# A change to a kernel

A Trainium2 kernel in raw Bass. Each change is traced through the code before it is run; then its result is given, and at the end why.

## The inputs

From the reference program:

~~~python
D_MODEL = 1024
BATCH = 1
SEQ = 256
DEPTH = 2
CHUNK = 64
HG_HEADS = 4
HG_DK = 128
HG_W = HG_HEADS * HG_DK
RET_HEADS = 4
RET_DK = 128
RET_DV = 256
RET_QK = RET_HEADS * RET_DK
RET_V = RET_HEADS * RET_DV
ML_HEADS = 4
ML_DK = 128
ML_DV = 256
ML_QK = ML_HEADS * ML_DK
ML_V = ML_HEADS * ML_DV
CONV_W = 4
D_FF = 4 * D_MODEL
EPS = 1e-6
GATE_CAP = 15.0
ROPE_BASE = 10000.0
N_EVEN = (DEPTH + 1) // 2
N_ODD = DEPTH // 2
EVEN_IN = 4 * HG_W + 2 * RET_QK + 2 * RET_V
EVEN_OUT = HG_W + RET_V
ODD_IN = 2 * ML_QK + 2 * ML_V + 2 * ML_HEADS
DEPTH_2 = 1
DN_HEADS = 4
DN_HEAD_DIM = 128
DN_WIDTH = DN_HEADS * DN_HEAD_DIM
DN_CONV = 4
DN_CHUNK = 64
MB_HEADS = 8
MB_HEAD_DIM = 64
MB_WIDTH = MB_HEADS * MB_HEAD_DIM
MB_BLOCK = 256
MB_TOPK = 3
MB_QCHUNK = 32
N_BRANCH = 2
IN_COLS = 4 * DN_WIDTH + 2 * DN_HEADS + 4 * MB_WIDTH + N_BRANCH * D_MODEL
NORM_EPS = 1e-6
_drawn_inputs = setup_inputs
def setup_inputs(seed=0):
    out = dict(first_inputs(seed))
    for name, value in second_inputs(seed + 1).items():
        if name != "x":
            out[name + "_2"] = value
    return out
def setup_inputs(seed=0):
    import zlib
    import numpy as np
    out = dict(_drawn_inputs(seed))
    spreads = {}
    factors = {'hg_lower_bound': 2.918,
     'od_conv_b': 7.428,
     'g_pre_2': 8.0,
     'g_post_2': 8.0,
     'a_log_2': 5.963,
     'dn_norm_g_2': 8.0}
    for name, (base, spread) in spreads.items():
        noise = np.random.default_rng([zlib.crc32(name.encode()), seed]).standard_normal(out[name].shape)
        drawn = base * np.exp(spread * noise) if base else spread * noise
        out[name] = jnp.asarray(drawn.astype(out[name].dtype))
    for name, factor in factors.items():
        out[name] = (out[name] * factor).astype(out[name].dtype)
    return out
~~~

## The kernel

This version passes the check below. Parts that the changes do not touch are left out, as marked.

~~~python
from contextlib import ExitStack
import numpy as np
import concourse.bass as bass
import concourse.mybir as mybir
from concourse.alu_op_type import AluOpType as ALU
F32 = mybir.dt.float32
F32R = mybir.dt.float32r
BF16 = mybir.dt.bfloat16
ACT = mybir.ActivationFunctionType
AX = mybir.AxisListType.X
P = 128
T = 256
TT = T // P
D = 1024
DC = D // P
EPS = 1e-6
H = 4
# ... lines 18 to 23 left out
def plan_tiles():
# ... lines 25 to 31 left out
    def rows(name, w, r0, n):
# ... lines 33 to 41 left out
    rows("ev_out", "ev_w_out", 0, 1536)
    def mlp(l):
        feature_major(f"up{l}_0", f"mlp_w1_{l}", 0)
        for i in range(8):
# ... lines 46 to 50 left out
            rows(f"down{l}_{i}", f"mlp_w2_{l}", 512 * i, 512)
    mlp(0)
    for i, name in enumerate(["mq", "mk", "mv0", "mv1", "mo0", "mo1"]):
        (feature_major if i < 2 else token_major)(name, "od_w_in", 512 * i)
    rows("od_out", "od_w_out", 0, 1024)
    mlp(1)
    feature_major("dk", "w_in", 512)
    feature_major("dq", "w_in", 0)
    token_major("dz", "w_in", 1536)
    feature_major("dv", "w_in", 1024)
    feature_major("bq", "w_in", 2056)
    feature_major("bk", "w_in", 2056 + 512)
    token_major("bv", "w_in", 2056 + 1024)
    token_major("bz", "w_in", 2056 + 1536)
    for i in range(2):
        token_major(f"gd{i}", "w_in", 4104 + 512 * i)
    rows("dn_out", "w_proj_dn", 0, 512)
    for i in range(2):
        token_major(f"gm{i}", "w_in", 4104 + 1024 + 512 * i)
    rows("mb_out", "w_proj_mb", 0, 512)
    rows("out", "w_out", 0, 1024)
    return tiles
TILES = plan_tiles()
# ... lines 74 to 92 left out
def plan_lin():
    g = ["*n0a", "*n0b", "hf", "hq", "hi", "rq", "rk", "rv0", "rv1", "hg", "rg0", "rg1", "*y0a", "*y0b", "*y0c"]
    def mlp(l):
        out = [f"*n{l}c", f"*n{l}d", f"up{l}_0"]
        for i in range(8):
            if i < 7:
                out.append(f"up{l}_{i + 1}")
            if ada_summed(l, i):
# ... lines 101 to 109 stand in the diff
_LIN = plan_lin()
LIN = {name.lstrip("*"): n for n, name in enumerate(_LIN)}
SPECIAL = {name[1:]: n for n, name in enumerate([g for g in _LIN if g[0] == "*"])}
def level_masks():
    s, t = np.arange(P)[:, None], np.arange(P)[None, :]
# ... lines 115 to 118 left out
def constants():
    f = np.float32
    s, t = np.arange(P)[:, None], np.arange(P)[None, :]
    ident = np.eye(P, dtype=f)
# ... lines 123 to 127 left out
    table = {"ident": ident, "ones": ones, "causal": causal, "block": block, "reset": reset}
    dk = 128
    w = np.arange(T)[None, :] - np.arange(P)[:, None]
    decay = [np.where(w >= 0, np.exp(np.log1p(-2.0 ** (-5 - h)) * np.maximum(w, 0)) * dk ** -0.5, 0.0) for h in range(H)]
    half = dk // 2
# ... lines 133 to 139 left out
    at, out = 0, {}
# ... lines 141 to 147 left out
COLS = [("n0g", 8), ("n0m", 8), ("n1g", 8), ("n1m", 8), ("gpre", 8), ("hlb", 12), ("hgn", 1), ("retn", 2), ("mln", 2),
        ("dnn", 1), ("convw", 32), ("convb", 8), ("convd", 48), ("bshift", 8), ("bscale", 8), ("c", 8),
        ("wg1", 64), ("wg2", 64), ("gateb", 2), ("alog", 1), ("dtb", 1)]
COL = {}
_at = 0
for _k, _w in COLS:
    COL[_k] = _at
# ... lines 155 to 167 stand in the diff
            ghg=10752, rv=11776, gret=13824, even=15872, y=0, pt=3072, junk=4608)
def build(nc, weights, cols, rows, const, const_even, masks, x_in, out, stop=None):
    with ExitStack() as ctx:
        def sb(name, shape, dt=F32):
            return ctx.enter_context(nc.sbuf_tensor(name, shape, dt))
        def sem(name):
            return ctx.enter_context(nc.semaphore(name))
        raw = sb("raw", [P, RAW, TILE])
        w_hi = sb("w_hi", [P, SPLIT, TILE], F32R)
        w_lo = sb("w_lo", [P, SPLIT, TILE], F32R)
        x = sb("x", [P, TT, D])
        h_hi = sb("h_hi", [P, 12, T], F32R)
        h_lo = sb("h_lo", [P, 12, T], F32R)
        f_hi = sb("f_hi", [P, 2, 4, T], F32R)
        f_lo = sb("f_lo", [P, 2, 4, T], F32R)
        rowbuf = sb("rowbuf", [P, D])
        ada_acc = sb("ada_acc", [P, 2, 512])
        colbuf = sb("colbuf", [P, NCOL])
# ... lines 186 to 197 stand in the diff
            return cst[0:rows_, C_AT[name][0]:C_AT[name][1]]
        ident, ones = const_of("ident"), const_of("ones")
        def ev(name, n=1024, off=0):
            return arena[:, E_AT[name] + off:E_AT[name] + off + n]
# ... lines 202 to 214 left out
        lin_special = sem("lin_special")
# ... lines 216 to 220 left out
        sd_ready = sem("sd_ready")
        xn_ready = sem("xn_ready")
        ht_hi = sem("ht_hi")
        f_hi_ready = sem("f_hi_ready")
# ... lines 225 to 230 stand in the diff
        abs_ready = sem("abs_ready")
        exp_ready = sem("exp_ready")
        rows_ready = sem("rows_ready")
        conv_ready = sem("conv_ready")
# ... lines 235 to 281 left out
            def after(s, n=1):
                seen[s.name] = seen.get(s.name, 0) + n
                eng.wait_ge(s, seen[s.name])
            return after
        def filled(eng, name):
            if name in SPECIAL:
                eng.wait_ge(lin_special, SPECIAL[name] + 1)
            else:
                eng.wait_ge(tile_used, ORDINAL[LAST[name]])
        def pair(name):
            return lin[LIN[name] % 2]
        def freed(name):
            return lin_free[LIN[name] % 2]
        def read_out(eng, name):
            eng.wait_ge(freed(name), LIN[name] // 2 + 1)
# ... lines 297 to 322 left out
        def _(pool):
# ... lines 324 to 326 left out
            for i in range({"even": 1, "mlp0": 2, "odd": 3, "mlp1": 4}.get(stop, 6)):
# ... lines 328 to 348 left out
                pool.dma_start(rowbuf[:, :], rows[i:i + 1, :].to_broadcast([P, D])).then_inc(s_row, 16)
        @block.tensor
        def _(pe):
            after = counter(pe)
            late = []
            def open_pair(name):
                g = LIN[name]
                if g >= 2:
                    pe.wait_ge(lin_free[g % 2], g // 2)
# ... lines 358 to 361 left out
            def passes(dst, st_hi, st_lo, mv_hi, mv_lo, first, last):
                pe.matmul(dst, st_hi, mv_hi, start=first, stop=False)
                pe.matmul(dst, st_hi, mv_lo, start=False, stop=False)
                return pe.matmul(dst, st_lo, mv_hi, start=False, stop=last)
# ... lines 366 to 412 left out
            def transposes(names, src, first=0):
                for i, name in enumerate(names):
# ... lines 415 to 419 left out
                    mm.then_inc(lin_special, 1)
                late.extend((first + 4 * i, name) for i, name in enumerate(names))
            def norm_in(names):
                for t in range(TT):
                    after(xn_ready)
                    for i, name in enumerate(names):
# ... lines 426 to 431 left out
                        if t == TT - 1:
                            mm.then_inc(lin_special, 1)
                late.extend((4 * i, name) for i, name in enumerate(names))
            def chunk(k):
                while late and k >= late[0][0]:
                    read_out(pe, late.pop(0)[1])
                return h_hi[:, k, :], h_lo[:, k, :]
# ... lines 439 to 454 left out
            def ada_sum(name):
# ... lines 456 to 460 left out
                mm.then_inc(lin_special, 1)
            pe.wait_ge(s_small, 32)
            norm_in(["n0a", "n0b"])
            def level_scores(l):
# ... lines 465 to 471 left out
                if l == 0:
                    read_out(pe, "hq")
# ... lines 474 to 503 left out
            read_out(pe, "hi")
# ... lines 505 to 521 left out
            read_out(pe, "rv0")
            read_out(pe, "rv1")
            def causal_pt(base):
                return lambda h, s, t: arena[:, base + h * 384 + (s + t) * P:base + h * 384 + (s + t + 1) * P]
            head_outputs(acc, 256, causal_pt(E_AT["pt"]), lambda h, s: ev("rv", 256, s * 1024 + h * 256)).then_inc(o_done, 1)
# ... lines 527 to 530 left out
                transposes(["y0c"], y_even, 8)
            accumulate_rows("ev_out", chunk, True, True, {1: lambda: transposes(["y0b"], y_even, 4), 2: last_heads})
            if not stages("mlp0"):
                return
            norm_in(["n0c", "n0d"])
# ... lines 536 to 557 stand in the diff
            def to_columns(which, base=O_AT["rows"]):
                for i, w in enumerate(which):
                    for t in range(TT):
                        at = (i * TT + t) * H
                        mm = pe.transpose(acc[:, at:at + H], row(w, base)[:, t * P:(t + 1) * P], ident[0:H, 0:H])
                mm.then_inc(cols_done, 1)
            def to_all_partitions(name, w, t0=0, n=T, base=O_AT["rows"]):
                open_pair(name)
                for h in range(H):
                    sel = ident[0:H, h:h + 1].to_broadcast([H, P])
                    mm = pe.matmul(pair(name)[:, h * n:(h + 1) * n], sel, row(w, base)[:, t0:t0 + n], start=True, stop=True)
# ... lines 569 to 577 stand in the diff
            to_columns((7, 9))
            project_token_major("mv1", (1,))
            to_all_partitions("mrow", 8)
            after(silu_ready, 2)
            after(cols_read)
            for h in range(H):
                k, q = (arena[:, O_AT[n] + h * T:O_AT[n] + (h + 1) * T] for n in "kq")
# ... lines 585 to 587 left out
            project_token_major("mo0")
            after(pt_ready)
            read_out(pe, "mv0")
            read_out(pe, "mv1")
            pt = causal_pt(O_AT["pt"])
            head_outputs(acc, 256, pt, lambda h, s: arena[:, O_AT["v"] + s * 1024 + h * 256:O_AT["v"] + s * 1024 + (h + 1) * 256])\
                .then_inc(o_done, 1)
            open_pair("mden")
            for t in range(TT):
                for h in range(H):
                    for s in range(t + 1):
                        mm = pe.matmul(pair("mden")[:, t * H + h:t * H + h + 1], pt(h, s, t), ones[:, 0:1], start=(s == 0), stop=(s == t))
            mm.then_inc(lin_special, 1)
            project_token_major("mo1", (0,))
# ... lines 602 to 604 left out
            transposes(["y1a"], y_odd)
            project_token_major("mo1", (1,))
            def last_heads():
                after(o_used)
                transposes(["y1b"], y_odd, 4)
            accumulate_rows("od_out", chunk, True, True, {1: last_heads})
# ... lines 611 to 616 left out
            def at(name, n=P, off=0):
                return arena[:, S_AT[name] + off:S_AT[name] + off + n]
            def srow(i):
                return row(i, S_AT["rows"])
            def fill(name, half):
                (project_feature_major if name in ("dk", "dq", "dv", "bq", "bk") else project_token_major)(name, (half,))
# ... lines 623 to 627 left out
            def inverse_lengths(name):
                open_pair(name)
                after(diag_ready)
                for i in range(8):
                    mm = pe.matmul(pair(name)[:, i * P:(i + 1) * P], ones, at("dia", P, i * P), start=True, stop=True)
# ... lines 633 to 641 stand in the diff
            project_token_major("dz")
            fill("dv", 0)
            after(cols_read)
            sum_squares("sqq")
            fill("dv", 1)
            inverse_lengths("dqn")
            after(erow_ready)
            after(cols_read)
            to_columns((7, 8, 4, 3, 0), S_AT["rows"])
            to_all_partitions("dbeta", 0, base=S_AT["rows"])
            to_all_partitions("drow", 7, base=S_AT["rows"])
# ... lines 653 to 659 left out
            def head_transposes(name, src):
                open_pair(name)
                for t in range(TT):
                    for h in range(H):
                        i = t * H + h
                        mm = pe.transpose(pair(name)[:, i * P:(i + 1) * P], at(src, P, h * T + t * P), ident)
                mm.then_inc(lin_special, 1)
            head_transposes("dkt", "k")
            fill("bq", 0)
            to_all_partitions("deg", 3, P, P, base=S_AT["rows"])
            fill("bq", 1)
            after(silu_ready, 3)
            head_transposes("dvt", "v")
            fillers = [(n, i) for n in ("bk", "bv", "bz", "gd0") for i in range(2)]
# ... lines 674 to 676 left out
            for i in range(8):
                mm = pe.transpose(acc[:, i * P:(i + 1) * P], at("Y", P, i * P), ident)
# ... lines 679 to 700 left out
            open_pair("gate")
            for i in range(2):
                mm = pe.matmul(pair("gate")[:, i * 512:(i + 1) * 512], ones, ada_acc[:, i, :], start=True, stop=True)
            mm.then_inc(lin_special, 1)
            after(inv_ready, 2)
            after(kbg_ready)
            read_out(pe, "dvt")
# ... lines 708 to 751 left out
            for g in range(3):
# ... lines 753 to 755 left out
                mm.then_inc(lin_special, 1)
# ... lines 757 to 766 left out
            mm.then_inc(lin_special, 1)
# ... lines 768 to 795 left out
        def _(act):
# ... lines 797 to 799 left out
            def link(ins):
                steps[0] += 1
                ins.then_inc(act_step, 1)
                act.wait_ge(act_step, steps[0])
            def split_until(n):
                for j in range(split_next[0], min(n, n_tiles)):
# ... lines 806 to 811 left out
                    act.copy(w_hi[:, o % SPLIT, :], raw[:, j % RAW, :]).then_inc(hi_done, 1)
# ... lines 813 to 836 left out
            def to_h(names, gain, bias=None, dst=h_hi, first=0):
                for i, name in enumerate(names):
                    filled(act, name)
                    for c in range(4):
                        k = first + 4 * i + c
                        ins = act.activation(dst[:, k, :], pair(name)[:, c * T:(c + 1) * T], ACT.Identity,
                                             scale=gain(k), bias=0.0 if bias is None else bias(k))
                        if c % 2 == 1:
                            ins.then_inc(ht_hi, 1)
            def head_squares(width, junk):
                for i in range(TT * H):
                    ins = act.activation(arena[:, junk + i * width:junk + (i + 1) * width], acc[:, i * width:(i + 1) * width], ACT.Square,
# ... lines 849 to 852 left out
            def mlp(l):
                for i in range(8):
                    ahead(f"up{l}_{i}")
                    name = f"up{l}_{i}"
                    filled(act, name)
# ... lines 858 to 860 left out
                    act.activation(r, pair(name)[:, :], ACT.Relu).then_inc(freed(name), 1)
                    read_out(act, name)
# ... lines 863 to 869 left out
            act.dma_start(cst[:, P:C_W], const[:, P:C_W]).then_inc(s_const, 16)
            for t in range(TT):
                act.wait_ge(x_loaded[t], 16)
                squares_in(t)
# ... lines 874 to 879 stand in the diff
            filled(act, "hf")
            act.activation(ev("Z0"), pair("hf")[:, :], ACT.Sigmoid).then_inc(freed("hf"), 1)
            ahead("hq")
            filled(act, "hq")
            act.activation(ev("qs"), pair("hq")[:, :], ACT.Silu).then_inc(freed("hq"), 1)
# ... lines 885 to 887 left out
            filled(act, "hi")
            act.copy(ev("vhg"), pair("hi")[:, :]).then_inc(freed("hi"), 1)
# ... lines 890 to 892 left out
            def swap_halves(name):
                ahead(name)
                filled(act, name)
                if name == "rk":
                    act.wait_ge(rope_ready, 1)
                act.copy(arena[0:64, E_AT["ghg"]:E_AT["ghg"] + 1024], pair(name)[64:128, :])
                act.copy(arena[64:128, E_AT["ghg"]:E_AT["ghg"] + 1024], pair(name)[0:64, :]).then_inc(swap_ready, 1)
            def copy_out(name, dst, func=ACT.Copy):
                ahead(name)
                filled(act, name)
                act.activation(dst.rearrange("p (t c) -> p t c", t=TT) if len(dst.shape) == 2 else dst,
                               pair(name)[:, :].rearrange("p (t c) -> p t c", t=TT), func).then_inc(freed(name), 1)
# ... lines 905 to 922 left out
            head_squares(128, E_AT["junk"])
            split_until(LAST["rg1"] + 1)
            def y_gain(k):
                return col("hgn") if k < 4 else col("retn", k % 2)
            to_h(["y0a"], y_gain)
            after(o_done)
            head_squares(256, E_AT["junk"])
# ... lines 930 to 932 left out
            to_h(["y0c"], y_gain, first=8)
            residual("ev_out", stages("mlp0"))
            if not stages("mlp0"):
                return
# ... lines 937 to 947 stand in the diff
                after(conv_ready)
                silu(dst, bias)
            def silu(dst, bias=None):
                for b in range(4):
                    d = arena[:, dst + b * T:dst + (b + 1) * T]
                    ins = act.activation(d, d, ACT.Silu, bias=0.0 if bias is None else col(bias[0], bias[1] + b))
# ... lines 954 to 960 stand in the diff
            conv_silu(O_AT["q"], ("convb", 0))
            copy_out("mk", arena[:, O_AT["pre"] + 1024:O_AT["pre"] + 2048])
# ... lines 963 to 969 stand in the diff
            split_until(LAST["mk"] + 3)
            copy_out("mv0", odd_half("v", 0))
            conv_silu(O_AT["k"], ("convb", 4))
            split_until(LAST["mv0"] + 3)
            act.wait_ge(cols_read, 1)
            act.activation(stat[:, 72:80], stat[:, 64:72], ACT.Exp).then_inc(exp_ready, 1)
            copy_out("mv1", odd_half("v", 1))
            after(w_diff_ready)
            w = arena[:, O_AT["w"]:O_AT["w"] + 1536]
            act.activation(w, w, ACT.Exp, scale=-1.0).then_inc(w_exp_ready, 1)
            split_until(LAST["mv1"] + 3)
            copy_out("mo0", odd_half("og", 0), ACT.Sigmoid)
            after(o_done)
            head_squares(256, O_AT["junk"])
            split_until(LAST["mo1"] + 1)
            to_h(["y1a"], lambda k: col("mln", k % 2))
            copy_out("mo1", odd_half("og", 1), ACT.Sigmoid)
            split_until(LAST["mo1"] + 3)
            to_h(["y1b"], lambda k: col("mln", k % 2), first=4)
            residual("od_out", stages("mlp1"))
            if not stages("mlp1"):
# ... lines 991 to 996 stand in the diff
            def at(name, n=1024, off=0):
                return arena[:, S_AT[name] + off:S_AT[name] + off + n]
            def srow(i):
                return row(i, S_AT["rows"])
# ... lines 1001 to 1007 stand in the diff
            act.wait_ge(silu_ready, 3)
            act.activation(at("sqk"), at("k"), ACT.Square).then_inc(l2_sq, 1)
# ... lines 1010 to 1016 stand in the diff
            conv_silu(S_AT["q"])
            act.wait_ge(silu_ready, 4)
            act.activation(at("sqq"), at("q"), ACT.Square).then_inc(l2_sq, 1)
            after(abs_ready)
            act.activation(stat[0:H, 60:61], col("alog", 0, 1, H), ACT.Exp)
            act.activation(srow(3), srow(2), ACT.Exp, scale=-1.0).then_inc(exp_ready, 1)
            copy_out("dz", at("z"), ACT.Silu)
            act.wait_ge(rows_ready, 2)
            act.wait_ge(exp_ready, 3)
            act.activation(srow(3), srow(9), ACT.Exp)
            act.activation(srow(4), srow(2), ACT.Exp).then_inc(erow_ready, 1)
            root_lengths()
            split_until(LAST["dz"] + 3)
            copy_out("dv", at("pre", 1024, 2048))
            filled(act, "dbeta")
            act.copy(at("beta"), pair("dbeta")[:, :]).then_inc(freed("dbeta"), 1)
            for o in (0, 1, 2, 3):
                for b in range(4):
                    d = at("v", T, b * T) if o == 0 else at("pre", T, (o - 1) * 1024 + b * T)
                    ins = act.activation(d, at("pre", T, 2048 + b * T), ACT.Copy, scale=col("convd", (8 + b) * 4 + 3 - o))
# ... lines 1037 to 1039 left out
            split_until(LAST["dv"] + 3)
            act.wait_ge(v_conv, 3)
            silu(S_AT["v"])
            copy_out("bq", at("bq"))
            act.wait_ge(cols_read, 4)
            filled(act, "dvt")
            for i in range(8):
                ins = act.activation(at("vb", P, i * P), pair("dvt")[:, i * P:(i + 1) * P], ACT.Copy, scale=stat[:, 128 + i:129 + i])
            ins.then_inc(freed("dvt"), 1)
            split_until(LAST["bq"] + 3)
            after(p_done)
            act.copy(at("X"), acc[:, 0:1024]).then_inc(inv_ready, 1)
            evac = {2: "bk", 4: "bv", 6: "bz"}
            for l in range(2, 8):
                split_until(LAST["bq"] + 2 + l)
                after(p_done)
                act.copy(at("Pm"), acc[:, 0:1024]).then_inc(p_copied, 1)
                if l in evac:
                    copy_out(evac[l], at(evac[l]), ACT.Silu if l == 6 else ACT.Copy)
            copy_out("gd0", at("sig_gd0"), ACT.Sigmoid)
            after(u_done)
            act.activation(at("wt", 512), acc[:, 512:1024], ACT.Copy, scale=-1.0).then_inc(wt_ready, 1)
            after(s_done)
            act.copy(at("S", 512), acc[:, 1024:1536]).then_inc(wt_ready, 1)
            after(o_done)
            head_squares(128, S_AT["vb"])
            split_until(LAST["gd0"] + 3)
            to_h(["dyt"], lambda k: col("dnn"), dst=f_hi[:, 1, :, :])
            copy_out("gd1", at("sig_gd1"), ACT.Sigmoid)
            after(mx_ready)
            for h in range(8):
                for t in range(TT):
                    s = at("s", P * (t + 1), h * 384 + t * P)
                    i = t * 8 + h
                    ins = act.activation(s, s, ACT.Exp, bias=stat[:, 16 + i:17 + i], accum_out=stat[:, 32 + i:33 + i])
            ins.then_inc(be_ready, 1)
            ahead("dn_out")
            for g in range(3):
                filled(act, f"bt{g}")
                act.copy(at("pt", 1024, g * 1024), pair(f"bt{g}")[:, :]).then_inc(freed(f"bt{g}"), 1)
# ... lines 1080 to 1089 left out
        def _(dve):
# ... lines 1091 to 1093 left out
            def link(ins):
                steps[0] += 1
                ins.then_inc(dve_step, 1)
                dve.wait_ge(dve_step, steps[0])
            def split_until(n):
                for j in range(split_next[0], min(n, n_tiles)):
                    r = raw[:, j % RAW, :]
                    if is_ada(j):
                        i, part = int(TILES[j][0][3:]), TILES[j][4] // 512
                        dve.wait_ge(loaded[j % RAW], 16 * (j // RAW + 1))
                        if i >= 2 and part == 0:
                            dve.wait_ge(lin_special, SPECIAL[f"ada{i - 2}"] + 1)
                        a = ada_acc[:, i % 2, :]
                        for k in range(4):
                            w = r[:, k * 512:(k + 1) * 512]
                            ck = stat[:, 48 + 4 * part + k:49 + 4 * part + k]
                            if part == 0 and k == 0:
# ... lines 1111 to 1119 left out
                    dve.tensor_tensor(w_lo[:, o % SPLIT, :], r, w_hi[:, o % SPLIT, :].bitcast(F32),
                                      ALU.subtract).then_inc(tile_split, 1)
# ... lines 1122 to 1135 left out
            def scales_in(t):
                tile_root(t)
                dve.tensor_scalar(arena[:, t * P:(t + 1) * P], ident, stat[:, t:t + 1], None, ALU.mult).then_inc(xn_ready, 1)
            def to_h(names, gain, bias=None, dst=(h_hi, h_lo), first=0):
                for i, name in enumerate(names):
                    for c in range(4):
# ... lines 1142 to 1147 left out
                        if bias is None:
                            ins = dve.scalar_tensor_tensor(lo, src, gain(k), hi, ALU.mult, ALU.subtract)
                        else:
                            tmp = arena[:, 4096 + k * T:4096 + (k + 1) * T]
                            link(dve.tensor_scalar(tmp, src, gain(k), bias(k), ALU.mult, ALU.add))
                            ins = dve.tensor_tensor(lo, tmp, hi, ALU.subtract)
                    ins.then_inc(freed(name), 1)
            def residual(name, then_norm=True, row=None):
                split_until(LAST[name] + 1)
                if row is None:
                    after(s_row, 16)
                    row = rowbuf[:, :]
                for t in range(TT):
                    accumulated(dve, name, t)
                    gained = arena[:, 6144 + t * D:6144 + (t + 1) * D]
                    tile_root(t, lambda: link(dve.tensor_tensor(gained, acc[:, t * D:(t + 1) * D], row, ALU.mult)))
                    dve.scalar_tensor_tensor(x[:, t, :], gained, stat[:, t:t + 1], x[:, t, :], ALU.mult, ALU.add).then_inc(x_done, 1)
                    if then_norm:
                        scales_in(t)
            dve.wait_ge(s_small, 32)
            for t in range(TT):
# ... lines 1169 to 1174 stand in the diff
            for r in range(3):
                ins = dve.tensor_tensor(stat[:, 60 + 4 * r:64 + 4 * r], hl[:, r, :], stat[:, 84:88], ALU.subtract)
            ins.then_inc(diff_ready, 1)
            after(decay_ready)
            link(dve.tensor_tensor(stat[:, 84:88], stat[:, 72:76], stat[:, 76:80], ALU.add))
# ... lines 1180 to 1184 left out
            dve.wait_ge(freed("hf"), LIN["hf"] // 2 + 1)
# ... lines 1186 to 1198 left out
            def diffs(l):
                m = (LEVELS + [128])[l - 1]
                if m < 64:
# ... lines 1202 to 1204 left out
                    edge = b[:, :, 0, m - 1:m].to_broadcast([P, n, m])
                    dve.tensor_tensor(d[:, :, 1, :], b[:, :, 1, :], edge, ALU.subtract)
                    dve.tensor_tensor(d[:, :, 0, :], edge, b[:, :, 0, :], ALU.subtract).then_inc(diff_ready, 1)
# ... lines 1208 to 1210 left out
                def end(c):
                    return b[:, :, c, 63:64].to_broadcast([P, H, 64])
                if m == 64:
                    for c in (0, 2):
                        dve.tensor_tensor(d[:, :, c, :], end(c), b[:, :, c, :], ALU.subtract)
                        ins = dve.tensor_copy(d[:, :, c + 1, :], b[:, :, c + 1, :])
                else:
                    link(dve.tensor_tensor(d[:, :, 0, :], end(0), b[:, :, 0, :], ALU.subtract))
                    dve.tensor_tensor(d[:, :, 0, :], d[:, :, 0, :], end(1), ALU.add)
                    dve.tensor_tensor(d[:, :, 1, :], end(1), b[:, :, 1, :], ALU.subtract)
# ... lines 1221 to 1232 left out
            def keep(l):
# ... lines 1234 to 1240 left out
                msk_l = msk[:, l * P:(l + 1) * P].rearrange("p (o t) -> p o t", o=1).to_broadcast([P, 8, P])
# ... lines 1242 to 1245 left out
            read_out(dve, "hq")
            def rope(name, dst):
                ahead(name)
                after(swap_ready)
                for j in range(2):
                    s = slice(j * 512, (j + 1) * 512)
                    dve.tensor_tensor(ev(dst)[:, s], pair(name)[:, s], ev_const("cos"), ALU.mult)
                    ins = dve.tensor_tensor(ev("ghg")[:, s], ev("ghg")[:, s], ev_const("sin"), ALU.mult)
                    if j == 1:
                        ins.then_inc(freed(name), 1)
                dve.wait_ge(freed(name), LIN[name] // 2 + 1)
# ... lines 1257 to 1290 left out
            read_out(dve, "hg")
# ... lines 1292 to 1296 left out
            pt = arena[:, E_AT["pt"]:E_AT["pt"] + 1536].rearrange("p (h t) -> p h t", h=H)
            sc = acc[:, :].rearrange("p (h t) -> p h t", h=H)
            dve.tensor_tensor(pt[:, :, 0:256], sc[:, :, 0:256], dec, ALU.mult)
            dve.tensor_tensor(pt[:, :, 256:384], sc[:, :, 256:384], dec[:, :, 0:128], ALU.mult).then_inc(pt_ready, 1)
            def y_gain(k):
                return col("hgn") if k < 4 else col("retn", k % 2)
# ... lines 1303 to 1307 left out
            read_out(dve, "rg0")
            scaled_heads(256, y_ret, (0, 1), lambda t, h: ev("gret", 256, t * 1024 + h * 256)).then_inc(o_used, 1)
            ahead("rg1")
            read_out(dve, "rg1")
# ... lines 1312 to 1320 left out
            def mlp(l):
                for i in range(8):
# ... lines 1323 to 1325 left out
                    read_out(dve, f"up{l}_{i}")
# ... lines 1327 to 1330 left out
                    dve.tensor_tensor(f_lo[:, i % 2, :, :], squares.rearrange("p (c t) -> p c t", c=4), f_hi[:, i % 2, :, :].bitcast(F32),
                                      ALU.subtract).then_inc(f_ready, 1)
            def ada_columns(i):
                filled(dve, f"ada{i}")
                p = pair(f"ada{i}")[:, 0:4]
                if i < 2:
                    dve.tensor_tensor(ada_col[:, 4 * i:4 * i + 4], p, col("bshift", 4 * i, 4), ALU.add).then_inc(freed(f"ada{i}"), 1)
                else:
                    j = 4 * (i - 2)
                    dst = ada_col[:, 8 + j:12 + j]
                    dve.tensor_tensor(dst, p, col("bscale", j, 4), ALU.add).then_inc(freed(f"ada{i}"), 1)
                    read_out(dve, f"ada{i}")
                    link(dve.tensor_scalar(dst, dst, 1.0, None, ALU.add))
                    dve.tensor_tensor(dst, dst, col("gpre", j, 4), ALU.mult)
# ... lines 1345 to 1356 stand in the diff
                read_out(dve, name)
                for j in reversed(range(taps)):
                    o = taps - 1 - j
                    for b in range(4):
                        src = arena[:, pre + b * T:pre + (b + 1) * T - o]
                        d = arena[:, dst + b * T + o:dst + (b + 1) * T]
                        w = col(weight, (chunk + b) * taps + j)
# ... lines 1364 to 1370 left out
            def log1p_exp(src, mag, e, z, z2, dst):
# ... lines 1372 to 1376 left out
                link(dve.tensor_tensor(z2, z, z, ALU.mult))
                link(dve.tensor_scalar(dst, z2, 1.0 / 17, None, ALU.mult))
                for i in range(7, 0, -1):
                    link(dve.scalar_tensor_tensor(dst, dst, 1.0 / (2 * i + 1), z2, ALU.add, ALU.mult))
# ... lines 1381 to 1392 stand in the diff
            link(dve.tensor_scalar(row(1), row(1), -15.0, None, ALU.mult))
            log1p_exp(row(1), row(2), row(3), row(4), row(5), row(6))
            split_until(LAST["mk"] + 3)
            link(dve.tensor_scalar(row(6), row(6), -1.0, None, ALU.mult))
            link(dve.memset(row(10), 1.0))
            link(dve.tensor_tensor_scan(row(11), row(10), row(6), 0.0, ALU.mult, ALU.add))
            link(dve.scalar_tensor_tensor(row(7), row(0), 15.0, row(11), ALU.mult, ALU.subtract))
            link(dve.tensor_tensor_scan(row(8), row(10), row(7), 0.0, ALU.mult, ALU.max))
            link(dve.tensor_tensor(row(9), row(11), row(8), ALU.add))
            dve.tensor_scalar(row(9), row(9), -1.0, None, ALU.mult).then_inc(rows_ready, 1)
            ahead("mv0")
            conv("mk", O_AT["pre"] + 1024, O_AT["k"], "convw", 4)
            split_until(LAST["mv0"] + 3)
# ... lines 1406 to 1408 left out
            ahead("mv1")
            filled(dve, "mrow")
            w3 = arena[:, O_AT["w"]:O_AT["w"] + 1536].rearrange("p (h t) -> p h t", h=H)
            for h in range(H):
                src = pair("mrow")[:, h * T:(h + 1) * T]
                dve.tensor_scalar(w3[:, h, 0:T], src, stat[:, 56 + h:57 + h], 0.0, ALU.subtract, ALU.max)
                ins = dve.tensor_scalar(w3[:, h, T:T + P], src[:, P:T], stat[:, 60 + h:61 + h], 0.0, ALU.subtract, ALU.max)
            ins.then_inc(freed("mrow"), 1)
            read_out(dve, "mrow")
            dve.engine_nop().then_inc(w_diff_ready, 1)
            split_until(LAST["mv1"] + 3)
            after(w_exp_ready)
            cm = const_of("causal").rearrange("p (o t) -> p o t", o=1).to_broadcast([P, H, 384])
            link(dve.tensor_tensor(w3, w3, cm, ALU.mult))
            after(sc_done)
            pt3 = arena[:, O_AT["pt"]:O_AT["pt"] + 1536].rearrange("p (h t) -> p h t", h=H)
            dve.scalar_tensor_tensor(pt3, sc[:, :, 0:384], 128 ** -0.5, w3, ALU.mult, ALU.mult).then_inc(pt_ready, 1)
            ahead("mo0")
            filled(dve, "mden")
            after(exp_ready)
            dve.tensor_copy(stat[:, 80:88], pair("mden")[:, 0:8]).then_inc(freed("mden"), 1)
            read_out(dve, "mden")
# ... lines 1431 to 1443 left out
            read_out(dve, "mo0")
            scaled_heads(256, y_odd, (0, 1),
                         lambda t, h: arena[:, O_AT["og"] + t * D + h * 256:O_AT["og"] + t * D + (h + 1) * 256]).then_inc(o_used, 1)
            split_until(LAST["mo1"] + 1)
            to_h(["y1a"], lambda k: col("mln", k % 2))
            ahead("mo1")
            read_out(dve, "mo1")
            y_last = half(arena[:, 0:2 * D], 1)
            dve.tensor_tensor(y_last, y_last, half(arena[:, O_AT["og"]:O_AT["og"] + 2 * D], 1), ALU.mult).then_inc(o_used, 1)
            split_until(LAST["mo1"] + 3)
            to_h(["y1b"], lambda k: col("mln", k % 2), first=4)
            residual("od_out", stages("mlp1"))
            if not stages("mlp1"):
# ... lines 1457 to 1462 stand in the diff
            def at(name, n=1024, off=0):
# ... lines 1464 to 1474 stand in the diff
                return m.rearrange("p (o t) -> p o t", o=1).to_broadcast([P, 8, P])
            def lengths(reads):
                after(cols_done)
                dve.tensor_scalar(stat[:, 16:24], acc[:, 0:8], EPS, None, ALU.add).then_inc(cols_read, 1)
# ... lines 1479 to 1482 left out
                r8 = stat[:, 0:8].rearrange("p (n o) -> p n o", o=1).to_broadcast([P, 8, P])
                dve.tensor_tensor(at("dia").rearrange("p (n t) -> p n t", n=8), over_blocks(ident), r8, ALU.mult).then_inc(diag_ready, 1)
            def normalised(name, dst, scale):
                filled(dve, name)
                dve.scalar_tensor_tensor(at(dst), at(dst), scale, pair(name)[:, :], ALU.mult, ALU.mult).then_inc(freed(name), 1)
                read_out(dve, name)
                dve.engine_nop().then_inc(l2_done, 1)
            lengths(2)
            ahead("dq")
            conv("dq", S_AT["pre"] + 1024, S_AT["q"], "convd", 0)
            normalised("dkn", "k", 1.0)
            split_until(LAST["dq"] + 3)
            read_out(dve, "drowg")
            log1p_exp(srow(1), srow(2), srow(3), srow(4), srow(5), srow(6))
            ahead("dz")
            link(dve.tensor_scalar(srow(1), srow(6), stat[0:H, 60:61], -1.0, ALU.mult, ALU.mult))
            link(dve.tensor_tensor_scan(srow(7), const_of("reset", H), srow(1), 0.0, ALU.mult, ALU.add))
            g, less, whole, rest = (srow(i).rearrange("p (t a m) -> p t a m", t=TT, a=2) for i in (7, 8, 9, 2))
            def end(a):
                return g[:, :, a, 63:64].to_broadcast([H, TT, 64])
            dve.tensor_tensor(less[:, :, 0, :], g[:, :, 0, :], end(0), ALU.subtract)
# ... lines 1504 to 1506 left out
            for a in range(2):
                ins = dve.tensor_tensor(rest[:, :, a, :], end(1), less[:, :, a, :], ALU.subtract)
            ins.then_inc(rows_ready, 1)
            lengths(3)
            split_until(LAST["dz"] + 3)
            ahead("dv")
# ... lines 1513 to 1516 left out
            normalised("dqn", "q", 128 ** -0.5)
            filled(dve, "drow")
            for h in range(H):
                for t in range(TT):
                    for a in range(2):
                        c = h * T + t * P + a * 64
                        j = 96 + (a * TT + t) * H + h
                        ins = dve.tensor_scalar(at("D", 64, c), pair("drow")[:, c:c + 64], stat[:, j:j + 1], 0.0, ALU.subtract, ALU.min)
            ins.then_inc(freed("drow"), 1)
            read_out(dve, "drow")
            dve.engine_nop().then_inc(w_diff_ready, 1)
            filled(dve, "dkt")
            for h in range(H):
                i = H + h
                dve.tensor_scalar(at("kbg", P, h * P), pair("dkt")[:, i * P:(i + 1) * P], stat[:, 136 + h:137 + h], None, ALU.mult)
                ins = dve.tensor_scalar(at("ke", P, h * P), pair("dkt")[:, h * P:(h + 1) * P], stat[:, 112 + h:113 + h], None, ALU.mult)
            ins.then_inc(freed("dkt"), 1)
            read_out(dve, "dkt")
            dve.engine_nop().then_inc(kbg_ready, 1)
            split_until(LAST["dv"] + 3)
            filled(dve, "deg")
            q3 = at("q").rearrange("p (h t) -> p h t", h=H)[:, :, P:T]
            dve.tensor_tensor(at("qg", 512).rearrange("p (h t) -> p h t", h=H), q3,
                              pair("deg")[:, 0:512].rearrange("p (h t) -> p h t", h=H), ALU.mult).then_inc(freed("deg"), 1)
            read_out(dve, "deg")
# ... lines 1542 to 1545 left out
            read_out(dve, "dbeta")
            link(dve.tensor_tensor(at("at"), at("D"), at("beta"), ALU.mult))
            after(sc_done)
            dve.tensor_tensor(at("qk"), at("D"), acc[:, 1024:2048], ALU.mult)
            dve.tensor_tensor(at("at"), at("at"), acc[:, 0:1024], ALU.mult).then_inc(at_ready, 1)
# ... lines 1551 to 1553 left out
            dve.tensor_tensor(y8, over_blocks(ident), y8, ALU.subtract).then_inc(inv_ready, 1)
            ahead("bq")
            split_until(LAST["bq"] + 3)
            for l in range(2, 8):
                split_until(LAST["bq"] + 2 + l)
                for i in range(2):
# ... lines 1560 to 1562 left out
                    dve.tensor_tensor(at("Y", 512, i * 512), at("Y", 512, i * 512), acc[:, i * 512:(i + 1) * 512],
                                      ALU.subtract).then_inc(inv_ready, 1)
# ... lines 1565 to 1571 left out
            dve.tensor_tensor(at("grow"), pair("gate")[:, :], rowbuf[:, :], ALU.add).then_inc(freed("gate"), 1)
# ... lines 1573 to 1589 left out
            def gated(i, gate):
# ... lines 1591 to 1595 left out
                else:
                    own = acc[:, i * 1024:(i + 1) * 1024].rearrange("p (t c) -> p t c", t=TT)
# ... lines 1598 to 1608 left out
            dve.tensor_tensor(y16, pair("by")[:, :].rearrange("p (n d) -> p n d", d=64), inv, ALU.mult).then_inc(freed("by"), 1)
            read_out(dve, "by")
            read_out(dve, "bz")
            dve.tensor_tensor(at("ymb"), at("ymb"), at("bz"), ALU.mult).then_inc(o_used, 1)
# ... lines 1613 to 1616 left out
            link(dve.tensor_tensor(at("grow"), at("grow"), rowbuf[:, :], ALU.mult))
# ... lines 1618 to 1625 left out
def _host_layout(i):
# ... lines 1627 to 1670 left out
    rows = np.stack([g[0, 1], g[0, 3], g[1, 1], g[1, 3], b[2 * D:], np.asarray(i["g_post_2"][0])])
# ... lines 1672 to 1684 left out
~~~

## The check

Each version is built for the chip and then run in the instruction-level simulator with its race detector on. The run must end, and the outputs must be finite and agree with the reference within bounds. A version can fail by a data race, a semaphore race, a deadlock, NaN or inf, wrong values, a read of memory that it has not written, or a refusal by the build. The simulator fills memory that was never written with NaN and refuses most reads of bytes that still belong to an earlier tile.

## Change 1, to the kernel above

~~~diff
--- before.py
+++ after.py
@@ -101,9 +101,9 @@
                 out.append("*" + ada_summed(l, i))
         return out
     g += mlp(0)
-    g += ["*n1a", "*n1b", "mq", "*mgate", "mk", "*mrowg", "mv0", "mv1", "*mrow", "mo0", "*mden", "mo1", "*y1a", "*y1b"]
+    g += ["*n1a", "*n1b", "mq", "*mrowg", "mk", "mv0", "mv1", "*mrow", "mo0", "*mden", "mo1", "*y1a", "*y1b"]
     g += mlp(1)
-    g += ["*n2a", "*n2b", "dk", "*dgate", "dq", "*drowg", "*dkn", "dz", "dv", "*dqn", "*dbeta", "*drow", "*dkt", "bq",
+    g += ["*n2a", "*n2b", "dk", "*drowg", "dq", "*dkn", "dz", "dv", "*dqn", "*dbeta", "*drow", "*dkt", "bq",
           "*deg", "*dvt", "bk", "bv", "bz", "gd0", "*gate", "gd1", "*dyt", "*bt0", "*bt1", "*bt2",
           "gm0", "*by", "gm1", "*byt", "*y2a", "*y2b"]
     return g
@@ -155,13 +155,13 @@
     _at += _w
 NCOL = _at
 ROWS = ["n0post", "n0mpost", "n1post", "n1mpost", "bgate", "gpost"]
-O_AT = dict(q=0, k=1024, v=2048, og=4096, w=6144, pt=7680, rows=9216, gt=13312, junk=13568, pre=15616, y=0)
+O_AT = dict(q=0, k=1024, v=2048, og=4096, w=6144, pt=7680, rows=9216, junk=13568, pre=15616, y=0)
 S_AT = dict(k=0, q=1024, v=2048, bq=3072, qg=4096, vb=5120, D=6144, at=7168, X=8192, Y=9216, Pm=10240, am=11264,
             qk=13312, z=14336, rows=15360,
             pre=10240,
             sqk=9216, sqq=8192, dia=6144, beta=8192,
             kbg=4608, ke=16640, v0=8192, v1=8704, S=10240, wt=10752,
-            bk=1024, bv=2048, bz=0, grow=15360, gt=4096, sig_gd0=7168, sig_gd1=6144,
+            bk=1024, bv=2048, bz=0, grow=15360, sig_gd0=7168, sig_gd1=6144,
             ydn=11264, s=8192, pt=11264, ymb=7168, mix=4096, sig_gm0=8192, sig_gm1=9216)
 ARENA = 17920
 E_AT = dict(qs=0, k=1024, b=2048, D=3072, Z0=4096, Z1=5120, scd=6144, sco=7168, vhg=7680, rq=8704, rk=9728,
@@ -186,12 +186,11 @@
         cst = sb("cst", [P, C_W])
         msk = sb("msk", [P, 8 * P], mybir.dt.uint16)
         stat = sb("stat", [P, 160])
-        wg_hi = sb("wg_hi", [P, 64], F32R)
-        wg_lo = sb("wg_lo", [P, 64], F32R)
         ada_col = sb("ada_col", [P, 16])
         arena = sb("arena", [P, ARENA])
         lin = [ctx.enter_context(nc.psum_tensor(f"lin{i}", [P, 1024], F32)) for i in range(2)]
         acc = ctx.enter_context(nc.psum_tensor("acc", [P, 2048], F32))
+        wg_hi, wg_lo = (h[:, 8:12, :].rearrange("p c t -> p (c t)").rearrange("p (k m) -> p k m", k=DC) for h in (h_hi, h_lo))
         def col(name, i=0, n=1, rows_=P):
             return colbuf[0:rows_, COL[name] + i:COL[name] + i + n]
         def const_of(name, rows_=P):
@@ -225,6 +224,7 @@
         f_ready = sem("f_ready")
         x_done = sem("x_done")
         c_ready = sem("c_ready")
+        zero_ready = sem("zero_ready")
         wg_hi_ready = sem("wg_hi_ready")
         wg_ready = sem("wg_ready")
         tanh_ready = sem("tanh_ready")
@@ -536,22 +536,11 @@
             mlp(0)
             if not stages("odd"):
                 return
-            def gate_columns(name):
+            def gate_rows(name):
                 open_pair(name)
                 after(wg_ready)
-                for t in range(TT):
-                    for k in range(DC):
-                        h = [part[:, t * P:(t + 1) * P] for part in chunk(k)]
-                        mm = passes(pair(name)[:, 8 * t:8 * t + 8], *h, wg_hi[:, 8 * k:8 * k + 8],
-                                    wg_lo[:, 8 * k:8 * k + 8], k == 0, k == DC - 1)
-                mm.then_inc(lin_special, 1)
-            def gate_rows(name, source, gt):
-                open_pair(name)
-                read_out(pe, source)
-                for g in range(2):
-                    for t in range(TT):
-                        mm = pe.transpose(pair(name)[0:H, g * T + t * P:g * T + (t + 1) * P],
-                                          arena[:, gt + 8 * t + 4 * g:gt + 8 * t + 4 * g + 4], ident)
+                for k in range(DC):
+                    mm = passes(pair(name)[:, 0:T], wg_hi[:, k, :], wg_lo[:, k, :], *chunk(k), k == 0, k == DC - 1)
                 mm.then_inc(lin_special, 1)
             def row(i, base=O_AT["rows"]):
                 return arena[0:H, base + i * T:base + (i + 1) * T]
@@ -569,9 +558,8 @@
                 mm.then_inc(lin_special, 1)
             norm_in(["n1a", "n1b"])
             project_feature_major("mq")
-            gate_columns("mgate")
+            gate_rows("mrowg")
             project_feature_major("mk")
-            gate_rows("mrowg", "mgate", O_AT["gt"])
             project_token_major("mv0")
             project_token_major("mv1", (0,))
             after(rows_ready)
@@ -633,9 +621,8 @@
                 mm.then_inc(lin_special, 1)
             norm_in(["n2a", "n2b"])
             project_feature_major("dk")
-            gate_columns("dgate")
+            gate_rows("drowg")
             fill("dq", 0)
-            gate_rows("drowg", "dgate", S_AT["gt"])
             sum_squares("sqk")
             fill("dq", 1)
             inverse_lengths("dkn")
@@ -874,6 +861,13 @@
             split_until(1)
             act.wait_ge(s_small, 32)
             to_h(["n0a", "n0b"], lambda k: col("n0g", k))
+            def gate_weights(name):
+                if name == "wg1":
+                    act.wait_ge(zero_ready, 1)
+                w = col(name, 0, 64).rearrange("p (k g h) -> p k g h", g=2, h=H)
+                for g in range(2):
+                    ins = act.copy(wg_hi[:, :, 32 * g:32 * g + H], w[:, :, g, :])
+                ins.then_inc(wg_hi_ready, 1)
             after(diff_ready)
             act.activation(stat[:, 72:84], stat[:, 60:72], ACT.Exp).then_inc(decay_ready, 1)
             ahead("hf")
@@ -937,11 +931,10 @@
             act.activation(stat[:, 48:56], col("c", 0, 8), ACT.Silu).then_inc(c_ready, 1)
             to_h(["n0c", "n0d"], lambda k: col("n0m", k))
             mlp(0)
+            gate_weights("wg1")
             residual("down0_7", stages("odd"))
             if not stages("odd"):
                 return
-            def gate_weights(name):
-                act.copy(wg_hi[:, :], col(name, 0, 64)).then_inc(wg_hi_ready, 1)
             def row(i, base=O_AT["rows"]):
                 return arena[0:H, base + i * T:base + (i + 1) * T]
             def conv_silu(dst, bias=None):
@@ -954,7 +947,6 @@
                 ins.then_inc(silu_ready, 1)
             def odd_half(name, j):
                 return arena[:, O_AT[name]:O_AT[name] + 2048].rearrange("p (t c) -> p t c", t=TT)[:, :, j * 512:(j + 1) * 512]
-            gate_weights("wg1")
             to_h(["n1a", "n1b"], lambda k: col("n1g", k))
             ahead("mq")
             copy_out("mq", arena[:, O_AT["pre"]:O_AT["pre"] + 1024])
@@ -963,7 +955,7 @@
             filled(act, "mrowg")
             after(tanh_ready)
             act.activation(row(0), pair("mrowg")[0:H, 0:T], ACT.Tanh, scale=1 / 15.0, bias=stat[0:H, 60:61])
-            act.activation(row(1), pair("mrowg")[0:H, T:2 * T], ACT.Tanh, scale=1 / 15.0,
+            act.activation(row(1), pair("mrowg")[32:32 + H, 0:T], ACT.Tanh, scale=1 / 15.0,
                            bias=stat[0:H, 61:62]).then_inc(freed("mrowg"), 1)
             after(abs_ready)
             act.activation(row(3), row(2), ACT.Exp, scale=-1.0).then_inc(exp_ready, 1)
@@ -991,6 +983,7 @@
                 return
             to_h(["n1c", "n1d"], lambda k: col("n1m", k))
             mlp(1)
+            gate_weights("wg2")
             residual("down1_7", stages("second"))
             if not stages("second"):
                 return
@@ -1001,7 +994,6 @@
             def root_lengths():
                 after(ms_ready)
                 act.activation(stat[:, 32:40], stat[:, 16:24], ACT.Sqrt).then_inc(sd_ready, 1)
-            gate_weights("wg2")
             to_h(["n2a", "n2b"], lambda k: ada_col[:, 8 + k:9 + k], lambda k: ada_col[:, k:k + 1])
             copy_out("dk", at("pre"))
             conv_silu(S_AT["k"])
@@ -1010,7 +1002,7 @@
             split_until(LAST["dk"] + 3)
             filled(act, "drowg")
             act.activation(srow(0), pair("drowg")[0:H, 0:T], ACT.Sigmoid)
-            act.activation(srow(1), pair("drowg")[0:H, T:2 * T], ACT.Identity, bias=col("dtb", 0, 1, H)).then_inc(freed("drowg"), 1)
+            act.activation(srow(1), pair("drowg")[32:32 + H, 0:T], ACT.Identity, bias=col("dtb", 0, 1, H)).then_inc(freed("drowg"), 1)
             root_lengths()
             copy_out("dq", at("pre", 1024, 1024))
             split_until(LAST["dq"] + 3)
@@ -1169,6 +1161,17 @@
                 scales_in(t)
             split_until(1)
             to_h(["n0a", "n0b"], lambda k: col("n0g", k))
+            def gate_weights(name):
+                if name == "wg1":
+                    eight = ident.rearrange("p (o m) -> p o m", o=1).to_broadcast([P, DC, P])
+                    link(dve.tensor_scalar(wg_lo, eight, 0.0, None, ALU.mult))
+                    dve.tensor_scalar(wg_hi, eight, 0.0, None, ALU.mult).then_inc(zero_ready, 1)
+                after(wg_hi_ready)
+                w = col(name, 0, 64).rearrange("p (k g h) -> p k g h", g=2, h=H)
+                for g in range(2):
+                    own = slice(32 * g, 32 * g + H)
+                    ins = dve.tensor_tensor(wg_lo[:, :, own], w[:, :, g, :], wg_hi[:, :, own].bitcast(F32), ALU.subtract)
+                ins.then_inc(wg_ready, 1)
             hl = col("hlb", 0, 12).rearrange("p (r h) -> p r h", r=3)
             link(dve.tensor_tensor(stat[:, 84:88], hl[:, 0, :], hl[:, 1, :], ALU.max))
             link(dve.tensor_tensor(stat[:, 84:88], stat[:, 84:88], hl[:, 2, :], ALU.max))
@@ -1345,12 +1348,10 @@
             to_h(["n0c", "n0d"], lambda k: col("n0m", k))
             after(c_ready)
             mlp(0)
+            gate_weights("wg1")
             residual("down0_7", stages("odd"))
             if not stages("odd"):
                 return
-            def gate_weights(name):
-                after(wg_hi_ready)
-                dve.tensor_tensor(wg_lo[:, :], col(name, 0, 64), wg_hi[:, :].bitcast(F32), ALU.subtract).then_inc(wg_ready, 1)
             def row(i, base=O_AT["rows"]):
                 return arena[0:H, base + i * T:base + (i + 1) * T]
             def conv(name, pre, dst, weight, chunk, taps=4):
@@ -1381,12 +1382,9 @@
                 link(dve.scalar_tensor_tensor(dst, dst, 1.0, z, ALU.add, ALU.mult))
                 link(dve.tensor_scalar(z2, src, 0.0, None, ALU.max))
                 link(dve.scalar_tensor_tensor(dst, dst, 2.0, z2, ALU.mult, ALU.add))
-            gate_weights("wg1")
             dve.tensor_scalar(stat[0:H, 60:62], col("gateb", 0, 2, H), 1 / 15.0, None, ALU.mult).then_inc(tanh_ready, 1)
             to_h(["n1a", "n1b"], lambda k: col("n1g", k))
             ahead("mq")
-            filled(dve, "mgate")
-            dve.tensor_copy(arena[:, O_AT["gt"]:O_AT["gt"] + 16], pair("mgate")[:, 0:16]).then_inc(freed("mgate"), 1)
             conv("mq", O_AT["pre"], O_AT["q"], "convw", 0)
             ahead("mk")
             read_out(dve, "mrowg")
@@ -1457,6 +1455,7 @@
                 return
             to_h(["n1c", "n1d"], lambda k: col("n1m", k))
             mlp(1)
+            gate_weights("wg2")
             residual("down1_7", stages("second"))
             if not stages("second"):
                 return
@@ -1464,11 +1463,8 @@
                 return arena[:, S_AT[name] + off:S_AT[name] + off + n]
             def srow(i):
                 return row(i, S_AT["rows"])
-            gate_weights("wg2")
             to_h(["n2a", "n2b"], lambda k: ada_col[:, 8 + k:9 + k], lambda k: ada_col[:, k:k + 1])
             ahead("dk")
-            filled(dve, "dgate")
-            dve.tensor_copy(at("gt", 16), pair("dgate")[:, 0:16]).then_inc(freed("dgate"), 1)
             conv("dk", S_AT["pre"], S_AT["k"], "convd", 4)
             split_until(LAST["dk"] + 3)
             def over_blocks(m):
~~~

### Trace

1. Hunks in order.
- `plan_lin`: "mgate" and "dgate" go; "mrowg" and "drowg" move up behind "mq" and "dk". Every later LIN and SPECIAL index shifts.
- `O_AT`/`S_AT`: `gt` goes.
- `wg_hi`, `wg_lo`: no longer own tensors, but views of `h_hi[:, 8:12, :]` and `h_lo[:, 8:12, :]`, shaped [128, 8, 128].
- New semaphore `zero_ready`.
- PE: `gate_columns` and the transposing `gate_rows` become one `gate_rows` with weights stationary; calls moved.
- ACT: `gate_weights` writes two 4-column groups per chunk, and runs after `mlp`, before the residual. The second gate is read at partitions 32:36.
- DVE: `gate_weights` zeroes the views for "wg1", then subtracts; the two `gt` copies go.

2. View shape. Four chunks of 256 columns make 1024 contiguous F32R, and `k=DC` is 8, so m = 128. For k=0 the view is chunk 8, columns 0:128; k=1 is chunk 8, columns 128:256; k=7 is chunk 11, columns 128:256. `h_hi` has 12 chunks, so the end is exact. `wg_hi[:, k, :]` is [128, 128], a legal stationary operand, and the product is [128, 256] in `pair(name)[:, 0:T]`: 256 fp32, within one bank.

3. Who else uses chunks 8 to 11? The printed writer is `to_h(["y0c"], y_gain, first=8)`, and the reader is `accumulate_rows("ev_out", ...)`, whose 1536 rows are 12 chunks. "n0c"/"n0d", "n1a"/"n1b", "n1c"/"n1d" and "n2a"/"n2b" fill 0 to 7. "od_out" has 1024 rows, and "y1b" starts at 4, so it ends at 7. The views are therefore free from ev_out's end until after drowg.

4. Can the zeroing overtake PE's ev_out reads? DVE runs `residual("ev_out", ...)` first, with `accumulated(dve, name, t)` for t=0 and 1, and then all of `mlp(0)`, which waits on groups that PE fills after ev_out. The body of `accumulated` is left out, but the up0 groups follow ev_out on PE and matmuls complete in program order. The old ACT writes reached DVE through `ht_hi` before its subtraction. So both old writes and old reads are ordered.

5. The zero handshake. DVE: `link(dve.tensor_scalar(wg_lo, eight, 0.0, ...))`, then the wg_hi zero with `.then_inc(zero_ready, 1)`, then `after(wg_hi_ready)`, value 1. ACT: `wait_ge(zero_ready, 1)`, two copies, `wg_hi_ready` +1 on the second. ACT is a strict FIFO engine, by the Trainium skill's PSUM page, so the first copy precedes that increment. DVE waits for nothing from ACT before zeroing beyond what ACT's `mlp(0)` did earlier in its queue, and ACT's wait needs only DVE's end of `mlp(0)`. There is no cycle. The zero source is `ident`, finite 0 and 1, so 0 results and never NaN.

6. Is the wg_lo difference ordered after the wg_lo zero? That zero is linked, so its completion is awaited; the wg_hi zero is ordered before ACT's copies by `zero_ready`, and those before DVE's reads by `wg_hi_ready`. The increment of `wg_ready` is on the second subtraction; DVE too is strict FIFO.

7. Weight indexing. Old code took `8 * k:8 * k + 8` with gate g at offset `4 * g`. The new `"p (k g h) -> p k g h", g=2, h=H` reads 8k+4g+h. Group g lands in columns 32g to 32g+3, so output rows are 0:4 for g=0 and 32:36 for g=1. k=0 g=1 reads 4:8; k=7 g=1 reads 60:64. Other stationary columns hold zero, so unused output rows are zeros, not garbage.

8. "wg2" skips the zeroing. Do the remaining 120 columns of each chunk stay zero? By step 3 nothing printed writes there in between, and wg2 overwrites the same eight. Could ACT's wg2 copies overtake PE's mrowg reads? ACT waits `filled(act, "mrowg")` much earlier in its queue, and PE completes in order. DVE's wg1 subtraction, which read wg_hi, precedes PE through `after(wg_ready)`, so it is covered. DVE's wg2 write follows `read_out(dve, "mrowg")`.

9. PE's operands in `gate_rows`: `chunk(k)` gives `h_hi[:, k, :]` [128, 256]; after "mq" the `late` list is drained, so no wait is skipped. `passes` does hi·hi, hi·lo, lo·hi with the sides swapped relative to `gate_columns`; the three products are the same set. `start` is true only at k=0's first matmul, `stop` at k=7's last.

10. Group order. With mq = a: mrowg a+1, mk a+2, mv0 a+3, mv1 a+4, mrow a+5, mo0 a+6, mden a+7. PE opens them in that order, and `lin_special` rises once for mrowg, before mrow, as SPECIAL lists. mv0 now waits for mrowg to be freed rather than mk. ACT frees mrowg after copying mq and mk, both projected already, and before `copy_out("mv0", ...)`; it needs also `tanh_ready` and `conv_ready`, which DVE gives without mv0. No ring forms.

11. Second part: dk = b+2, drowg b+3, dq b+4, dkn b+5, dz b+6, dv b+7. dkn waits for drowg, freed by ACT before its `root_lengths()`; dz waits for dq, freed after; dv waits for dkn, freed by DVE in `normalised("dkn", ...)`. DVE's `conv("dq", ...)` needs dq's second half, which PE issues before `inverse_lengths("dkn")`. This runs through too. The lost `mgate`/`dgate` waits served the `gt` buffer alone, and those groups no longer exist, so each `lin_free` count still gets one increment per group.

12. ACT's new read `pair("mrowg")[32:32 + H, 0:T]` writes row(1) on partitions 0:4, with bias `stat[0:H, 61:62]` at partition 0. Start 32 is a quadrant start, and the kernel already moves partitions on ACT in `swap_halves`. The bias has a different start than the input. The quadrant hazard in the Trainium skill's VectorE page concerns the Vector engine with two SBUF inputs; here the engine is ACT and the input is in PSUM. The Trainium skill does not say that ACT's pointer bias must share the input's start, so this stays a small build risk. The bias value pairs by channel, head h with partition h, and the rows agree.

13. Bank access: ACT's two reads of the pair come after `filled`, and the next writer of that pair waits for `freed`, incremented on the second read. No collision.

14. Weighing: no ordering, index or space fault was found; SBUF use shrinks. The riskiest new access is the zeroed view over `h_hi[:, 8:12, :]`, closed by ev_out being the only earlier user and by `act.wait_ge(zero_ready, 1)`; the remaining doubt is the bias start in step 12. The forecast is a pass.

Verdict before the run: it passes the check (chance of passing: 85 in 100).

### Result

The version passed the check.

## Why change 1 passed

A near version deadlocked:

~~~text
DeadlockException: Deadlock detected!
simulate(): machine quiescent with 10 timeline(s) still parked — deadlock:
  Core 0: ACT is stuck at I-6390 (TensorCopy, kernel.py:869): zero_ready (Sem127) is 0 and must be >= 1. Nothing found on this core adds to it.
  Core 0: DVE is stuck at I-7459 (TensorTensor, kernel.py:1112): hi_done (Sem110) is 56 and must be >= 57. ACT I-6394 (TensorCopy, kernel.py:799) would add 1, but comes 3 instructions after I-6390, where ACT is stuck; 81 more instructions would add to it.
[cut]
~~~

From that version to this one:

~~~diff
--- before.py
+++ after.py
@@ -1164,6 +1164,7 @@
             def gate_weights(name):
                 if name == "wg1":
-                    link(dve.memset(wg_lo, 0.0))
-                    dve.memset(wg_hi, 0.0).then_inc(zero_ready, 1)
+                    eight = ident.rearrange("p (o m) -> p o m", o=1).to_broadcast([P, DC, P])
+                    link(dve.tensor_scalar(wg_lo, eight, 0.0, None, ALU.mult))
+                    dve.tensor_scalar(wg_hi, eight, 0.0, None, ALU.mult).then_inc(zero_ready, 1)
                 after(wg_hi_ready)
                 w = col(name, 0, 64).rearrange("p (k g h) -> p k g h", g=2, h=H)
@@ -1348,4 +1349,5 @@
             after(c_ready)
             mlp(0)
+            gate_weights("wg1")
             residual("down0_7", stages("odd"))
             if not stages("odd"):
~~~

The likeliest break is the handshake between ACT and DVE around the aliased weight views. ACT's `gate_weights("wg1")` waits with `act.wait_ge(zero_ready, 1)`, and the only printed increment is in DVE's function of the same name: `.then_inc(zero_ready, 1)`. It exists only if DVE's `gate_weights("wg1")` is called. In the passing version that call stands after `mlp(0)` and before `residual("down0_7", stages("odd"))`, matching ACT's.

The place matters too. DVE's residual opens with `split_until(LAST[name] + 1)`, which depends on ACT's `hi_done`; zeroing after it would leave ACT unable to supply those copies.

The near version lacked the added line `gate_weights("wg1")` on DVE. Its message fits: ACT is parked at I-6390 with `zero_ready` 0, and "Nothing found on this core adds to it". DVE had gone on to I-7459 and needed `hi_done` 57, with 56 reached; ACT's I-6394 would supply it, 3 instructions behind the stuck one.

The rule, from code and message: a wait needs an emitted increment whose own engine does not first wait for the stalled one's later work. The view itself is safe because the last printed earlier user of chunks 8 to 11 is `ev_out`, and wg1's zeros persist for wg2.

The trace in hindsight. Step 5 decided it: it paired ACT's wait with DVE's zeroing and found that DVE reaches it after `mlp(0)` without needing ACT's later work. It did not spell out that DVE's residual would need `hi_done` had the order been reversed. Steps 3, 7 and 8 closed the aliasing and the zero columns. One sentence of step 1 is too broad, without effect on the verdict: "mk" keeps its LIN index, since "mrowg" takes the place of "mgate" before it, so not every later index shifts. Step 4 leaned on the left-out body of `accumulated` and on left-out lines of DVE's `to_h`, without guessing at values. The pass settles step 12's doubt for the build and simulator: the bias at partition 0 with input at partition 32 is accepted. That bias on a chip: not run.

To carry over. When a change adds a wait on one engine whose only increment lies in a helper function on another, check that the helper is called there, and before any wait that needs the first engine to go on.
